# A change to a kernel

A Trainium2 kernel in Tile for eight cores. Each change is traced through the code before it is run; then its result is given, and at the end why.

## The inputs

From the reference program:

~~~python
D_MODEL = 1024
BATCH = 1
SEQ = 2048
DEPTH = 1
CHUNK = 64
HEAD_DIM = 64
N_HEADS_A = 8
N_HEADS_B = 8
D_A = N_HEADS_A * HEAD_DIM
D_B = N_HEADS_B * HEAD_DIM
D_MIX = D_A + D_B
N_LEFT_CHUNKS = 8
BAND_CHUNKS = N_LEFT_CHUNKS + 1
REL_CLIP = 128
Q_BLOCK = 128
D_FF = 2816
CONV_WIDTH = 3
LN_EPS = 1e-5
DEEPNORM_ALPHA = (2.0 * DEPTH) ** 0.25
DEEPNORM_BETA = (8.0 * DEPTH) ** -0.25
PROJ_COLS = 3 * D_A + N_HEADS_A + 3 * D_B
SPLITS = (D_A, 2 * D_A, 3 * D_A, 3 * D_A + N_HEADS_A,
          3 * D_A + N_HEADS_A + D_B, 3 * D_A + N_HEADS_A + 2 * D_B)
kernel_name = "hymba_style_fox_chunkband_convffn_deepnorm"
_drawn_inputs = setup_float32
def setup_float32(seed: int = 0) -> dict:
    key = jax.random.key(0)
    ks = jax.random.split(key, 16)
    f32 = jnp.float32
    x = jax.random.normal(ks[0], (BATCH, SEQ, D_MODEL), f32)
    col_scale = np.ones((PROJ_COLS,), np.float32)
    col_scale[2 * D_A:3 * D_A] = DEEPNORM_BETA
    col_scale[SPLITS[5]:] = DEEPNORM_BETA
    w_in = jax.random.normal(ks[1], (DEPTH, D_MODEL, PROJ_COLS), f32) * (D_MODEL ** -0.5) * jnp.asarray(col_scale)
    b_forget = jax.random.uniform(ks[2], (DEPTH, N_HEADS_A), f32, 2.0, 5.0)
    rel_bias = jax.random.normal(ks[3], (DEPTH, N_HEADS_B, 2 * REL_CLIP + 1), f32) * 0.5
    w_out = jax.random.normal(ks[4], (DEPTH, D_MIX, D_MODEL), f32) * (D_MIX ** -0.5) * DEEPNORM_BETA
    ln1_g = 1.0 + 0.05 * jax.random.normal(ks[5], (DEPTH, D_MODEL), f32)
    ln1_b = 0.02 * jax.random.normal(ks[6], (DEPTH, D_MODEL), f32)
    w_up = jax.random.normal(ks[7], (DEPTH, D_MODEL, 2 * D_FF), f32) * (D_MODEL ** -0.5)
    conv_w = jax.random.normal(ks[8], (DEPTH, CONV_WIDTH, 2 * D_FF), f32) * (CONV_WIDTH ** -0.5)
    conv_b = 0.02 * jax.random.normal(ks[9], (DEPTH, 2 * D_FF), f32)
    w_down = jax.random.normal(ks[10], (DEPTH, D_FF, D_MODEL), f32) * (D_FF ** -0.5) * DEEPNORM_BETA
    ln2_g = 1.0 + 0.05 * jax.random.normal(ks[11], (DEPTH, D_MODEL), f32)
    ln2_b = 0.02 * jax.random.normal(ks[12], (DEPTH, D_MODEL), f32)
    return {"x": x, "w_in": w_in, "b_forget": b_forget, "rel_bias": rel_bias, "w_out": w_out,
            "ln1_g": ln1_g, "ln1_b": ln1_b, "w_up": w_up, "conv_w": conv_w, "conv_b": conv_b,
            "w_down": w_down, "ln2_g": ln2_g, "ln2_b": ln2_b}
def setup_float32(seed=0):
    import zlib
    import numpy as np
    out = dict(_drawn_inputs(seed))
    spreads = {}
    factors = {'rel_bias': 7.119, 'conv_b': 6.395, 'ln2_b': 2.892}
    for name, (base, spread) in spreads.items():
        noise = np.random.default_rng([zlib.crc32(name.encode()), seed]).standard_normal(out[name].shape)
        drawn = base * np.exp(spread * noise) if base else spread * noise
        out[name] = __import__('jax').numpy.asarray(drawn.astype(out[name].dtype))
    for name, factor in factors.items():
        out[name] = (out[name] * factor).astype(out[name].dtype)
    return out
def setup_inputs():
    return {k: jnp.asarray(v).astype(jnp.bfloat16) for k, v in setup_float32(0).items()}
~~~

## The kernel

This version passes the check below.

~~~python
import math
import numpy as np
import concourse.bass as bass
import concourse.tile as tile
from concourse import mybir
from concourse.kernels.custom_comms.mesh import tile_mesh_allgather_device
F32 = mybir.dt.float32
BF = mybir.dt.bfloat16
I32 = mybir.dt.int32
AF = mybir.ActivationFunctionType
OP = mybir.AluOpType
ALPHA = 2.0 ** 0.25
EPS = 1e-5
GROUPS = [list(range(8))]
N_PAIR = 22
EARLY = 15
AXES = ("core_a", "core_b", "hbm")
def input_shard_spec():
    return {
        "rel_bias": (None, AXES, None),
        "b_forget": (None, AXES),
    }
def kernel(tc, ins, outs):
    nc = tc.nc
    x = ins["x"][0]
    w_in = ins["w_in"][0]
    w_out = ins["w_out"][0]
    w_up = ins["w_up"][0]
    w_down = ins["w_down"][0]
    out = outs[0][0]
    pid = nc.partition_id()
    KB = 1024
    pools = []
    def pool(**kw):
        p = tc.tile_pool(**kw)
        pools.append(p)
        return p.__enter__()
    man = pool(name="man", bufs=1)
    cst = pool(name="cst", bufs=1)
    wk = pool(name="wk", bufs=2)
    ps = pool(name="ps", bufs=1, space=bass.MemoryType.PSUM)
    xT = man.tile([128, 8, 2064], BF, name="xT", offset=0)
    wd_a = man.tile([128, 16, 1024], BF, name="wd_a", offset=0)
    wd_b = man.tile([128, 6, 1024], BF, name="wd_b", offset=33 * KB)
    base = 45 * KB
    QA = man.tile([128, 2048], BF, name="QA", offset=base)
    KA = man.tile([128, 2048], BF, name="KA", offset=base + 4 * KB)
    QB = man.tile([128, 2048], BF, name="QB", offset=base + 8 * KB)
    KBt = man.tile([128, 2048], BF, name="KBt", offset=base + 12 * KB)
    V = man.tile([128, 16, 130], BF, name="V", offset=base + 16 * KB)
    base_p = base + 20 * KB + 256
    n_p = 2
    PAs = [man.tile([128, 16, 128], BF, name=f"PA{i}", offset=base_p + i * 5376) for i in range(n_p)]
    PBs = [man.tile([128, 5, 128], BF, name=f"PB{i}", offset=base_p + i * 5376 + 4096) for i in range(n_p)]
    n_late = N_PAIR - EARLY
    late_bytes = n_late * 4 * KB
    end_p = max(base_p + n_p * 5376, base + late_bytes)
    wu_late = [
        man.tile([128, 8, 2, 128], BF, name=f"wul{i}", offset=base + i * 4 * KB) for i in range(n_late)
    ]
    off = (end_p + 31) // 32 * 32
    wo = man.tile([128, 8, 1024], BF, name="wo", offset=off)
    every = man.tile([128, 8, 1024], BF, name="every", offset=off)
    off += 16 * KB
    wu_early = man.tile([128, 8, 2, EARLY * 128], BF, name="wue", offset=off)
    off += EARLY * 4 * KB
    wq = man.tile([128, 8, 128], BF, name="wq", offset=off)
    wk_ = man.tile([128, 8, 128], BF, name="wk_", offset=off + 2 * KB)
    wv = man.tile([128, 8, 129], BF, name="wv", offset=off + 4 * KB)
    rT = man.tile([128, 8, 130], F32, name="rT", offset=off)
    r2s = [man.tile([128, 1024], F32, name=f"r2f{b}", offset=off) for b in range(2)]
    off += 6176
    ident = cst.tile([128, 128], BF, name="ident")
    nc.gpsimd.memset(ident[:], 0.0)
    nc.gpsimd.affine_select(ident[:], ident[:], pattern=[[-1, 128]], compare_op=OP.not_equal, fill=1.0,
                            base=0, channel_multiplier=1)
    tri = cst.tile([128, 128], F32, name="tri")
    nc.gpsimd.memset(tri[:], 1.0)
    nc.gpsimd.affine_select(tri[:], tri[:], pattern=[[1, 128]], compare_op=OP.is_ge, fill=0.0,
                            base=0, channel_multiplier=-1)
    onesf = cst.tile([128, 128], F32, name="onesf")
    nc.gpsimd.memset(onesf[:], 1.0)
    ones_m = cst.tile([128, 128], BF, name="ones_m")
    nc.gpsimd.memset(ones_m[:], 1.0 / 1024.0)
    def wslice(c0, n, reg_mult):
        return w_in[:, bass.ds(pid * reg_mult + c0, n)].rearrange("(k p) c -> p k c", p=128)
    nc.scalar.dma_start(wq[:, :, 0:64], wslice(0, 64, 64))
    nc.scalar.dma_start(wk_[:, :, 0:64], wslice(512, 64, 64))
    nc.scalar.dma_start(wq[:, :, 64:128], wslice(1544, 64, 64))
    nc.scalar.dma_start(wk_[:, :, 64:128], wslice(2056, 64, 64))
    nc.scalar.dma_start(wv[:, :, 0:64], wslice(1024, 64, 64))
    nc.scalar.dma_start(wv[:, :, 64:128], wslice(2568, 64, 64))
    nc.scalar.dma_start(wv[:, :, 128:129], wslice(1536, 1, 1))
    nc.vector.memset(xT[:, :, 0:16], 0.0)
    for h in range(2):
        for kk in range(8):
            nc.sync.dma_start(xT[:, kk, 16 + h * 1024:16 + (h + 1) * 1024],
                              x[h * 1024:(h + 1) * 1024, kk * 128:(kk + 1) * 128], transpose=True)
    bfg = cst.tile([128, 1], BF, name="bfg")
    nc.gpsimd.dma_start(bfg[:], ins["b_forget"][0:1, 0:1].broadcast_to([128, 1]))
    rb_row = cst.tile([1, 384], BF, name="rb_row")
    nc.gpsimd.dma_start(rb_row[:, 0:257], ins["rel_bias"][0])
    nc.gpsimd.tensor_copy(rb_row[:, 257:384], rb_row[:, 256:257].broadcast_to([1, 127]))
    rb_dram = nc.dram_tensor("rb_dram", [1, 384], BF)
    nc.gpsimd.dma_start(rb_dram[:, :], rb_row[:])
    bt_raw = cst.tile([128, 256], BF, name="bt_raw")
    rb_skew = nc.dram_tensor("rb_skew", [128, 400], BF)
    nc.gpsimd.dma_start(rb_skew[:, 0:384], rb_dram[:, :].broadcast_to([128, 384]))
    toep = bass.AP(rb_skew[:, :].tensor, 128, [[399, 128], [1, 256]])
    nc.gpsimd.dma_start(bt_raw[:], toep)
    c_far = cst.tile([128, 1], BF, name="c_far")
    nc.gpsimd.dma_start(c_far[:], ins["rel_bias"][0, 0:1, 256:257].broadcast_to([128, 1]))
    BT = cst.tile([128, 256], F32, name="BT")
    nc.vector.tensor_scalar(BT[:], bt_raw[:], c_far[:], None, OP.subtract)
    nc.vector.memset(BT[64:128, 0:64], -30000.0)
    cwr = cst.tile([44, 4, 128], BF, name="cwr")
    nc.gpsimd.dma_start(cwr[:, 0:3, :], ins["conv_w"][0].rearrange("j (t c) -> t j c", c=128))
    nc.gpsimd.dma_start(cwr[:, 3, :], ins["conv_b"][0].rearrange("(t c) -> t c", c=128))
    lnr = cst.tile([8, 2, 128], BF, name="lnr")
    nc.gpsimd.dma_start(lnr[:, 0, :], ins["ln1_g"][0].rearrange("(t c) -> t c", c=128))
    nc.gpsimd.dma_start(lnr[:, 1, :], ins["ln1_b"][0].rearrange("(t c) -> t c", c=128))
    g2 = cst.tile([128, 1024], BF, name="g2")
    b2 = cst.tile([128, 1024], BF, name="b2")
    nc.gpsimd.dma_start(g2[:], ins["ln2_g"][0:1, :].broadcast_to([128, 1024]))
    nc.gpsimd.dma_start(b2[:], ins["ln2_b"][0:1, :].broadcast_to([128, 1024]))
    msk_np = np.ones((8, 128), np.float32)
    msk_np[0] = 0.0
    msk_t = nc.inline_tensor(msk_np, name="halo_mask")
    hmask = cst.tile([128, 1], F32, name="hmask")
    nc.gpsimd.dma_start(hmask[:], msk_t[bass.ds(pid, 1), :].rearrange("a p -> p a"))
    big = []
    def load(dst, src):
        i = nc.sync.dma_start(dst, src)
        if len(big) >= 2:
            tc.add_manual_dep(i.ins, big[-2].ins.name,
                              mybir.DependencyInfo(mybir.DependencyClass.Sync, mybir.DependencyReason.DATA),
                              reason="pace")
        big.append(i)
    def load_up(f):
        for vg in range(2):
            c0 = vg * 2816 + f * 128
            src = w_up[:, c0:c0 + (256 if f < EARLY - 1 else 128)].rearrange("(k p) c -> p k c", p=128)
            if f < EARLY:
                load(wu_early[:, :, vg, f * 128:f * 128 + (256 if f < EARLY - 1 else 128)], src)
            else:
                load(wu_late[f - EARLY][:, :, vg, :], src)
    def load_down(f):
        t = wd_a[:, f:f + 2, :] if f < 16 else wd_b[:, f - 16:f - 14, :]
        load(t, w_down[f * 128:(f + 2) * 128, :].rearrange("(k p) c -> p k c", p=128))
    def load_weights():
        for c in range(2):
            for hh in range(2):
                load(wo[hh * 64:(hh + 1) * 64, :, c * 512:(c + 1) * 512],
                     w_out[hh * 512:(hh + 1) * 512, c * 512:(c + 1) * 512].rearrange("(r p) c -> p r c", p=64))
        for f in range(0, EARLY, 2):
            load_up(f)
            load_down(f)
        for f in range(16, 22, 2):
            load_down(f)
    cw_ps = ps.tile([128, 4, 64], BF, tag="o", bufs=2, name="cw_ps")
    for j in range(4):
        nc.tensor.transpose(cw_ps[:, j, 0:44], cwr[:, j, :], ident[0:44, 0:44])
    ln_ps = ps.tile([128, 2, 64], BF, tag="o", bufs=2, name="ln_ps")
    for j in range(2):
        nc.tensor.transpose(ln_ps[:, j, 0:8], lnr[:, j, :], ident[0:8, 0:8])
    cw = cst.tile([128, 4, 44], F32, name="cw")
    nc.vector.tensor_copy(cw[:], cw_ps[:, :, 0:44])
    ln1 = cst.tile([128, 2, 8], F32, name="ln1")
    nc.vector.tensor_copy(ln1[:], ln_ps[:, :, 0:8])
    nc.vector.memset(V[:, :, 64:65], 1.0)
    nc.vector.memset(V[:, :, 129:130], 1.0)
    nc.vector.memset(QB[0:64, :], 0.0)
    nc.vector.memset(QA[64:96, :], 1.0)
    nc.vector.memset(KA[64:96, :], 1.0)
    Fz = cst.tile([128, 16], F32, name="Fz")
    lf = cst.tile([128, 16], F32, name="lf")
    incl = cst.tile([128, 16], F32, name="incl")
    excl = cst.tile([128, 16], F32, name="excl")
    bff = cst.tile([128, 1], F32, name="bff")
    nc.vector.tensor_copy(bff[:], bfg[:])
    ones8 = cst.tile([128, 8], F32, name="ones8")
    nc.vector.memset(ones8[:], 1.0)
    cum3 = cst.tile([128, 2, 3, 8], BF, name="cum3")
    def proj(h):
        s_q = [ps.tile([128, 512], F32, tag="s", bufs=4, name=f"pq{h}{c}") for c in range(2)]
        s_k = [ps.tile([128, 512], F32, tag="s", bufs=4, name=f"pk{h}{c}") for c in range(2)]
        v_d = ps.tile([128, 2, 512], F32, tag="d", bufs=1, name=f"pvd{h}")
        v_o = ps.tile([128, 512], F32, tag="o", bufs=2, name=f"pvo{h}")
        def vdst(t):
            if t < 6:
                return v_d[:, t // 3, (t % 3) * 129:(t % 3) * 129 + 129]
            return v_o[:, (t - 6) * 129:(t - 6) * 129 + 129]
        for kk in range(8):
            for c in range(2):
                t0 = 16 + h * 1024 + c * 512
                nc.tensor.matmul(s_q[c][:], wq[:, kk, :], xT[:, kk, t0:t0 + 512], start=kk == 0, stop=kk == 7)
                nc.tensor.matmul(s_k[c][:], wk_[:, kk, :], xT[:, kk, t0:t0 + 512], start=kk == 0, stop=kk == 7)
            for t in range(8):
                t0 = 16 + h * 1024 + t * 128
                first_in_bank = t in (0, 3, 6)
                nc.tensor.matmul(vdst(t), xT[:, kk, t0:t0 + 128], wv[:, kk, :],
                                 start=(kk == 0 and first_in_bank), stop=kk == 7, skip_group_check=True)
        for c in range(2):
            cs = slice(h * 1024 + c * 512, h * 1024 + (c + 1) * 512)
            nc.scalar.activation(QA[0:64, cs], s_q[c][0:64, :], AF.Copy, scale=0.125)
            nc.vector.tensor_scalar(QB[64:128, cs], s_q[c][64:128, :], 0.125, None, OP.mult)
            nc.scalar.copy(KA[0:64, cs], s_k[c][0:64, :])
            nc.vector.tensor_copy(KBt[:, cs], s_k[c][:])
        for g in range(3):
            n = 3 if g < 2 else 2
            src = v_d[:, g, 0:387] if g < 2 else v_o[:, 0:258]
            src = src.rearrange("p (t c) -> p t c", c=129)
            t0 = h * 8 + g * 3
            for a in range(2):
                nc.vector.tensor_copy(V[:, t0:t0 + n, a * 65:a * 65 + 64], src[:, :, a * 64:a * 64 + 64])
            nc.vector.tensor_scalar(Fz[:, t0:t0 + n], src[:, :, 128], bff[:], None, OP.add)
    def cum_chain(h):
        hs = slice(h * 8, h * 8 + 8)
        ab = wk.tile([128, 8], F32, name="ab")
        nc.scalar.activation(ab[:], Fz[:, hs], AF.Abs)
        ex = wk.tile([128, 8], F32, name="ex")
        nc.scalar.activation(ex[:], ab[:], AF.Exp, scale=-1.0)
        lg = wk.tile([128, 8], F32, name="lg")
        nc.scalar.activation(lg[:], ex[:], AF.Ln, bias=1.0)
        nc.vector.scalar_tensor_tensor(lf[:, hs], Fz[:, hs], 0.0, lg[:], OP.min, OP.subtract)
        init = 0.0 if h == 0 else incl[:, 7:8]
        nc.vector.tensor_tensor_scan(incl[:, hs], ones8[:], lf[:, hs], init, OP.mult, OP.add)
        nc.vector.tensor_tensor(excl[:, hs], incl[:, hs], lf[:, hs], OP.subtract)
        c_ps = ps.tile([128, 8], F32, tag="o", bufs=2, name=f"c_ps{h}")
        nc.tensor.matmul(c_ps[:], tri[:], lf[:, hs], start=True, stop=False)
        nc.tensor.matmul(c_ps[:], onesf[:], excl[:, hs], start=False, stop=True)
        r0 = wk.tile([128, 8], F32, name="r0")
        nc.vector.tensor_copy(r0[:], c_ps[:])
        nc.vector.tensor_copy(cum3[:, h, 0, :], r0[:])
        r1 = wk.tile([128, 8], F32, name="r1")
        nc.vector.tensor_tensor(r1[:], r0[:], cum3[:, h, 0, :], OP.subtract)
        nc.vector.tensor_copy(cum3[:, h, 1, :], r1[:])
        r2 = wk.tile([128, 8], F32, name="r2")
        nc.vector.tensor_tensor(r2[:], r1[:], cum3[:, h, 1, :], OP.subtract)
        nc.vector.tensor_copy(cum3[:, h, 2, :], r2[:])
        t_ps = ps.tile([24, 128], BF, tag="o", bufs=2, name=f"t_ps{h}")
        nc.tensor.transpose(t_ps[:], cum3[:, h, :, :].rearrange("p a b -> p (a b)"), ident[:])
        cpos = wk.tile([24, 128], BF, name="cpos")
        cneg = wk.tile([24, 128], BF, name="cneg")
        nc.vector.tensor_copy(cpos[:], t_ps[:])
        nc.vector.tensor_scalar(cneg[:], t_ps[:], -1.0, None, OP.mult)
        for j in range(3):
            for dst, src, row in ((QA, cpos, 64 + j), (KA, cneg, 67 + j)):
                nc.gpsimd.dma_start(
                    dst[row:row + 1, h * 1024:(h + 1) * 1024].rearrange("o (t q) -> o t q", q=128),
                    src[j * 8:(j + 1) * 8, :])
    proj(0)
    cum_chain(0)
    proj(1)
    cum_chain(1)
    load_weights()
    xres = cst.tile([128, 8, 2, 130], BF, name="xres")
    for b in range(2):
        nc.vector.tensor_copy(xres[:, :, b, :], xT[:, :, bass.ds(pid * 128 + (b * 1024 + 14), 130)])
    ys = [cst.tile([128, 8, 130], BF, name=f"ys{b}") for b in range(2)]
    yr = [cst.tile([128, 8, 130], BF, name=f"yr{b}") for b in range(2)]
    nc.vector.memset(ys[0][:, 0, 0:2], 0.0)
    def attention(qt):
        q = slice(qt * 128, (qt + 1) * 128)
        PA = PAs[qt % n_p]
        PB = PBs[qt % n_p]
        for g in range(0, qt + 1, 4):
            n = min(4, qt + 1 - g)
            s = ps.tile([128, 512], F32, tag="s", bufs=4, name="sA")
            for i in range(n):
                kt = g + i
                nc.tensor.matmul(s[:, i * 128:(i + 1) * 128], KA[0:70, kt * 128:(kt + 1) * 128], QA[0:70, q],
                                 start=True, stop=True)
            nc.scalar.activation(PA[:, g:g + n, :].rearrange("p a b -> p (a b)"), s[:, 0:n * 128], AF.Exp)
        nc.gpsimd.affine_select(PA[:, qt, :], PA[:, qt, :], pattern=[[1, 128]], compare_op=OP.is_ge, fill=0.0,
                                base=0, channel_multiplier=-1)
        kts = [qt - i for i in range(5) if qt - i >= 0]
        s = ps.tile([128, 512], F32, tag="s", bufs=4, name="sB")
        near = kts[:2]
        for i, kt in enumerate(near):
            nc.tensor.matmul(s[:, i * 128:(i + 1) * 128], KBt[:, kt * 128:(kt + 1) * 128], QB[:, q],
                             start=True, stop=True)
        nn = len(near) * 128
        nc.vector.tensor_tensor(s[:, 0:nn], s[:, 0:nn], BT[:, 0:nn], OP.add)
        nc.scalar.activation(PB[:, 0:len(near), :].rearrange("p a b -> p (a b)"), s[:, 0:nn], AF.Exp)
        far = kts[2:]
        if far:
            s2 = ps.tile([128, 512], F32, tag="s", bufs=4, name="sB2")
            for i, kt in enumerate(far):
                nc.tensor.matmul(s2[:, i * 128:(i + 1) * 128], KBt[:, kt * 128:(kt + 1) * 128], QB[:, q],
                                 start=True, stop=True)
            nc.scalar.activation(PB[:, 2:2 + len(far), :].rearrange("p a b -> p (a b)"), s2[:, 0:len(far) * 128], AF.Exp)
        if len(kts) == 5:
            nc.gpsimd.memset(PB[0:64, 4, 64:128], 0.0)
        o = ps.tile([128, 2, 128], F32, tag="o", bufs=2, name="o")
        for kt in range(qt + 1):
            nc.tensor.matmul(o[:, 0, 0:65], PA[:, kt, :], V[:, kt, 0:65], start=kt == 0, stop=kt == qt)
        for i, kt in enumerate(kts):
            nc.tensor.matmul(o[:, 1, 0:65], PB[:, i, :], V[:, kt, 65:130], start=i == 0, stop=i == len(kts) - 1)
        rec = wk.tile([128, 2, 1], F32, name="rec")
        nc.vector.reciprocal(rec[:], o[:, :, 64:65])
        y = wk.tile([128, 2, 64], BF, name="y")
        nc.vector.tensor_tensor(y[:], o[:, :, 0:64], rec[:].broadcast_to([128, 2, 64]), OP.mult)
        yt = ps.tile([128, 128], BF, tag="o", bufs=2, name="yt")
        nc.tensor.transpose(yt[:], y[:].rearrange("p a b -> p (a b)"), ident[:])
        b, S = divmod(qt, 8)
        nc.vector.tensor_copy(ys[b][:, S, 2:130], yt[:])
        if qt < 15:
            b1, S1 = divmod(qt + 1, 8)
            nc.vector.tensor_copy(ys[b1][:, S1, 0:2], yt[:, 126:128])
    def exchange(b):
        with tc.collective(replica_groups=GROUPS, shared_outs=[yr[b][:]], sems=1) as cc:
            (recv,) = cc.sems
            inc = cc.remote_dma_broadcast_einops(yr[b][:], ys[b][:], remote_sem=recv,
                                                 rearrange="R p S f -> S p R f")
            cc.wait_inc(recv, inc, acquire=[yr[b][:]])
    def rsqrt(dst, v, shape):
        sh = wk.tile(shape, I32, name=f"rs_i{shape[1]}", bufs=1)
        nc.vector.tensor_scalar(sh[:], v.bitcast(I32), 1, None, OP.logical_shift_right)
        yi = wk.tile(shape, I32, name=f"rs_y{shape[1]}", bufs=1)
        nc.vector.tensor_scalar(yi[:], sh[:], -1.0, float(0x5F3759DF), OP.mult, OP.add)
        cur = yi[:].bitcast(F32)
        for it in range(3):
            a = wk.tile(shape, F32, name=f"rs_a{shape[1]}", bufs=1)
            nc.vector.tensor_tensor(a[:], cur, cur, OP.mult)
            nc.vector.scalar_tensor_tensor(a[:], a[:], -0.5, v, OP.mult, OP.mult)
            nxt = dst if it == 2 else wk.tile(shape, F32, name=f"rs_n{shape[1]}{it}", bufs=1)[:]
            nc.vector.scalar_tensor_tensor(nxt, a[:], 1.5, cur, OP.add, OP.mult)
            cur = nxt
    x1T = [cst.tile([128, 8, 130], BF, name=f"x1T{b}") for b in range(2)]
    x1k = [cst.tile([128, 1024], BF, name=f"x1k{b}") for b in range(2)]
    def outproj_ln(b):
        rbf = wk.tile([128, 8, 130], BF, tag="rbf", name="rbf", bufs=1)
        for g in range(3):
            n = 3 if g < 2 else 2
            op = ps.tile([128, 3, 130], F32, tag="o", bufs=2, name="op")
            for i in range(n):
                m = g * 3 + i
                for R in range(8):
                    nc.tensor.matmul(op[:, i, :], wo[:, R, m * 128:(m + 1) * 128], yr[b][:, R, :],
                                     start=R == 0, stop=R == 7)
            nc.vector.scalar_tensor_tensor(rT[:, g * 3:g * 3 + n, :], xres[:, g * 3:g * 3 + n, b, :], ALPHA,
                                           op[:, 0:n, :], OP.mult, OP.add)
            nc.scalar.copy(rbf[:, g * 3:g * 3 + n, :], rT[:, g * 3:g * 3 + n, :])
        mean = ps.tile([128, 130], F32, tag="o", bufs=2, name="mean")
        for m in range(8):
            nc.tensor.matmul(mean[:], ones_m[:], rbf[:, m, :], start=m == 0, stop=m == 7)
        sq = wk.tile([128, 8, 130], BF, tag="rbf", name="sq", bufs=1)
        nc.vector.tensor_tensor(rT[:], rT[:], mean[:].unsqueeze(1).broadcast_to([128, 8, 130]), OP.subtract)
        nc.scalar.activation(sq[:], rT[:], AF.Square)
        var = ps.tile([128, 130], F32, tag="o", bufs=2, name="var")
        for m in range(8):
            nc.tensor.matmul(var[:], ones_m[:], sq[:, m, :], start=m == 0, stop=m == 7)
        ve = wk.tile([128, 130], F32, name="ve", bufs=1)
        nc.vector.tensor_scalar(ve[:], var[:], EPS, None, OP.add)
        rstd = wk.tile([128, 130], F32, name="rstd", bufs=1)
        rsqrt(rstd[:], ve[:], [128, 130])
        nc.vector.tensor_tensor(rT[:], rT[:], rstd[:].unsqueeze(1).broadcast_to([128, 8, 130]), OP.mult)
        for m in range(8):
            if m % 2:
                nc.vector.tensor_scalar(x1T[b][:, m, :], rT[:, m, :], ln1[:, 0, m:m + 1], ln1[:, 1, m:m + 1],
                                        OP.mult, OP.add)
            else:
                nc.scalar.activation(x1T[b][:, m, :], rT[:, m, :], AF.Identity, scale=ln1[:, 0, m:m + 1],
                                     bias=ln1[:, 1, m:m + 1])
        if b == 0:
            nc.vector.tensor_scalar(x1T[b][:, :, 0:2], x1T[b][:, :, 0:2], hmask[:], None, OP.mult)
        xp = ps.tile([128, 1024], BF, tag="o", bufs=2, name="xp")
        for m in range(8):
            nc.tensor.transpose(xp[:, m * 128:(m + 1) * 128], x1T[b][:, m, 2:130], ident[:])
        nc.vector.tensor_copy(x1k[b][:], xp[:])
    def wup_tile(kk, vg, f):
        if f < EARLY:
            return wu_early[:, kk, vg, f * 128:(f + 1) * 128]
        return wu_late[f - EARLY][:, kk, vg, :]
    def wdn_tile(f, n):
        t = wd_a[:, f, :] if f < 16 else wd_b[:, f - 16, :]
        return t[:, n * 512:(n + 1) * 512]
    def load_late():
        for f in range(EARLY, N_PAIR):
            load_up(f)
    LAG = 3
    def ffn(b):
        acc = ps.tile([128, 2, 512], F32, tag="d", bufs=1, name=f"acc{b}")
        hs = {}
        def up(f):
            u = ps.tile([128, 2, 130], F32, tag="s", bufs=4, name="u")
            for vg in range(2):
                for kk in range(8):
                    nc.tensor.matmul(u[:, vg, :], wup_tile(kk, vg, f), x1T[b][:, kk, :], start=kk == 0, stop=kk == 7)
            t = wk.tile([128, 2, 128], F32, name="cv", bufs=3)
            for vg in range(2):
                ch = vg * 22 + f
                nc.scalar.activation(t[:, vg, :], u[:, vg, 2:130], AF.Identity, scale=cw[:, 2, ch:ch + 1],
                                     bias=cw[:, 3, ch:ch + 1])
                nc.vector.scalar_tensor_tensor(t[:, vg, :], u[:, vg, 1:129], cw[:, 1, ch:ch + 1], t[:, vg, :],
                                               OP.mult, OP.add)
                nc.vector.scalar_tensor_tensor(t[:, vg, :], u[:, vg, 0:128], cw[:, 0, ch:ch + 1], t[:, vg, :],
                                               OP.mult, OP.add)
            ge = wk.tile([128, 128], F32, name="ge", bufs=3)
            nc.scalar.activation(ge[:], t[:, 1, :], AF.Gelu_apprx_tanh)
            h = wk.tile([128, 128], BF, name="h", bufs=6)
            nc.vector.tensor_tensor(h[:], t[:, 0, :], ge[:], OP.mult)
            hs[f] = h
        def down(f):
            for n in range(2):
                nc.tensor.matmul(acc[:, n, :], hs[f][:], wdn_tile(f, n), start=f == 0, stop=f == N_PAIR - 1)
        for f in range(N_PAIR):
            up(f)
            if f >= LAG:
                down(f - LAG)
        for f in range(N_PAIR - LAG, N_PAIR):
            down(f)
        r2 = r2s[b]
        st = wk.tile([128, 2, 6], F32, name="st")
        for n in range(2):
            nc.vector.scalar_tensor_tensor(r2[:, n * 512:(n + 1) * 512], x1k[b][:, n * 512:(n + 1) * 512], ALPHA,
                                           acc[:, n, :], OP.mult, OP.add)
            nc.vector.bn_stats(st[:, n, :], r2[:, n * 512:(n + 1) * 512])
        mv = wk.tile([128, 2], F32, name="mv")
        nc.vector.bn_aggr(mv[:], st[:].rearrange("p a b -> p (a b)"))
        ve = wk.tile([128, 1], F32, name="ve2")
        nc.vector.tensor_scalar(ve[:], mv[:, 1:2], EPS, None, OP.add)
        rstd = wk.tile([128, 1], F32, name="rstd2")
        rsqrt(rstd[:], ve[:], [128, 1])
        ot = wk.tile([128, 1024], BF, name="ot", bufs=1)
        nc.vector.scalar_tensor_tensor(r2[:], r2[:], mv[:, 0:1], g2[:], OP.subtract, OP.mult)
        nc.vector.scalar_tensor_tensor(ot[:], r2[:], rstd[:], b2[:], OP.mult, OP.add)
        tile_mesh_allgather_device(tc, every[:], ot[:], "R p f -> S p R f", replica_groups=GROUPS)
        nc.sync.dma_start(out[b * 1024:(b + 1) * 1024, :].rearrange("(r p) f -> p r f", p=128), every[:])
    for qt in range(8):
        attention(qt)
    exchange(0)
    for qt in range(8, 16):
        attention(qt)
    exchange(1)
    load_late()
    outproj_ln(0)
    ffn(0)
    outproj_ln(1)
    ffn(1)
    for p in reversed(pools):
        p.__exit__(None, None, None)
~~~

## The check

Each version is built for the chip and then run in the instruction-level simulator with its race detector on. The run must end, and the outputs must be finite and agree with the reference within bounds. A version can fail by a data race, a semaphore race, a deadlock, NaN or inf, wrong values, a read of memory that it has not written, or a refusal by the build. The simulator fills memory that was never written with NaN and refuses most reads of bytes that still belong to an earlier tile. Tile gives a tile its slot at its first write; tiles of one tag take their slots in the order in which the code first writes them, while other ready work may be reordered; a deadlock over slots is found when the kernel is built.

## Change 1, to the kernel above

~~~diff
--- before.py
+++ after.py
@@ -13,7 +13,7 @@
 EPS = 1e-5
 GROUPS = [list(range(8))]
 N_PAIR = 22
-EARLY = 15
+EARLY = 12
 AXES = ("core_a", "core_b", "hbm")
 def input_shard_spec():
     return {
@@ -43,15 +43,17 @@
     wd_a = man.tile([128, 16, 1024], BF, name="wd_a", offset=0)
     wd_b = man.tile([128, 6, 1024], BF, name="wd_b", offset=33 * KB)
     base = 45 * KB
-    QA = man.tile([128, 2048], BF, name="QA", offset=base)
-    KA = man.tile([128, 2048], BF, name="KA", offset=base + 4 * KB)
-    QB = man.tile([128, 2048], BF, name="QB", offset=base + 8 * KB)
-    KBt = man.tile([128, 2048], BF, name="KBt", offset=base + 12 * KB)
-    V = man.tile([128, 16, 130], BF, name="V", offset=base + 16 * KB)
+    QAs = [man.tile([128, 512], BF, name=f"QA{i}", offset=base + i * KB) for i in range(4)]
+    KAs = [man.tile([128, 512], BF, name=f"KA{i}", offset=base + (4 + i) * KB) for i in range(4)]
+    QBs = [man.tile([128, 512], BF, name=f"QB{i}", offset=base + (8 + i) * KB) for i in range(4)]
+    KBs = [man.tile([128, 512], BF, name=f"KB{i}", offset=base + (12 + i) * KB) for i in range(4)]
+    Vs = [man.tile([128, 4, 130], BF, name=f"V{i}", offset=base + 16 * KB + i * 1056) for i in range(4)]
     base_p = base + 20 * KB + 256
-    n_p = 2
+    n_p = 4
     PAs = [man.tile([128, 16, 128], BF, name=f"PA{i}", offset=base_p + i * 5376) for i in range(n_p)]
     PBs = [man.tile([128, 5, 128], BF, name=f"PB{i}", offset=base_p + i * 5376 + 4096) for i in range(n_p)]
+    def tl(t4, i):
+        return t4[i // 4][:, (i % 4) * 128:(i % 4) * 128 + 128]
     n_late = N_PAIR - EARLY
     late_bytes = n_late * 4 * KB
     end_p = max(base_p + n_p * 5376, base + late_bytes)
@@ -167,53 +169,78 @@
     nc.vector.tensor_copy(cw[:], cw_ps[:, :, 0:44])
     ln1 = cst.tile([128, 2, 8], F32, name="ln1")
     nc.vector.tensor_copy(ln1[:], ln_ps[:, :, 0:8])
-    nc.vector.memset(V[:, :, 64:65], 1.0)
-    nc.vector.memset(V[:, :, 129:130], 1.0)
-    nc.vector.memset(QB[0:64, :], 0.0)
-    nc.vector.memset(QA[64:96, :], 1.0)
-    nc.vector.memset(KA[64:96, :], 1.0)
+    for i in range(4):
+        nc.gpsimd.memset(Vs[i][:, :, 64:65], 1.0)
+        nc.gpsimd.memset(Vs[i][:, :, 129:130], 1.0)
+        nc.gpsimd.memset(QBs[i][0:64, :], 0.0)
     Fz = cst.tile([128, 16], F32, name="Fz")
     lf = cst.tile([128, 16], F32, name="lf")
     incl = cst.tile([128, 16], F32, name="incl")
     excl = cst.tile([128, 16], F32, name="excl")
     bff = cst.tile([128, 1], F32, name="bff")
     nc.vector.tensor_copy(bff[:], bfg[:])
+    fq = cst.tile([128, 2, 70, 8], BF, name="fq")
+    nc.vector.memset(fq[:, 0, :, :], 0.0)
+    nc.vector.memset(fq[:, 0, 67:70, :], 1.0)
+    nc.vector.memset(fq[:, 1, :, :], 0.0)
+    nc.vector.memset(fq[:, 1, 64:67, :], -1.0)
+    nident = cst.tile([128, 128], BF, name="nident")
+    nc.vector.tensor_scalar(nident[:], ident[:], -1.0, None, OP.mult)
     ones8 = cst.tile([128, 8], F32, name="ones8")
     nc.vector.memset(ones8[:], 1.0)
-    cum3 = cst.tile([128, 2, 3, 8], BF, name="cum3")
-    def proj(h):
-        s_q = [ps.tile([128, 512], F32, tag="s", bufs=4, name=f"pq{h}{c}") for c in range(2)]
-        s_k = [ps.tile([128, 512], F32, tag="s", bufs=4, name=f"pk{h}{c}") for c in range(2)]
-        v_d = ps.tile([128, 2, 512], F32, tag="d", bufs=1, name=f"pvd{h}")
-        v_o = ps.tile([128, 512], F32, tag="o", bufs=2, name=f"pvo{h}")
-        def vdst(t):
-            if t < 6:
-                return v_d[:, t // 3, (t % 3) * 129:(t % 3) * 129 + 129]
-            return v_o[:, (t - 6) * 129:(t - 6) * 129 + 129]
+    def qk_mm(i, kk, dq, dk):
+        t0 = 16 + i * 512
+        nc.tensor.matmul(dq[:], wq[:, kk, :], xT[:, kk, t0:t0 + 512], start=kk == 0, stop=kk == 7)
+        nc.tensor.matmul(dk[:], wk_[:, kk, :], xT[:, kk, t0:t0 + 512], start=kk == 0, stop=kk == 7)
+    def v_mm(t, kk, dst, first):
+        t0 = 16 + t * 128
+        nc.tensor.matmul(dst, xT[:, kk, t0:t0 + 128], wv[:, kk, :], start=(kk == 0 and first), stop=kk == 7,
+                         skip_group_check=True)
+    def qk_out(i, dq, dk):
+        nc.scalar.activation(QAs[i][0:64, :], dq[0:64, :], AF.Copy, scale=0.125)
+        nc.vector.tensor_scalar(QBs[i][64:128, :], dq[64:128, :], 0.125, None, OP.mult)
+        nc.scalar.copy(KAs[i][0:64, :], dk[0:64, :])
+        nc.vector.tensor_copy(KBs[i][:], dk[:])
+    def v_out(t0, n, bank):
+        src = bank[:, 0:n * 129].rearrange("p (t c) -> p t c", c=129)
+        i, u = divmod(t0, 4)
+        m = min(n, 4 - u)
+        if m < n:
+            v_out_part(t0 + m, n - m, src[:, m:n, :])
+        v_out_part(t0, m, src[:, 0:m, :])
+    def v_out_part(t0, n, src):
+        i, u = divmod(t0, 4)
+        for a in range(2):
+            nc.vector.tensor_copy(Vs[i][:, u:u + n, a * 65:a * 65 + 64], src[:, :, a * 64:a * 64 + 64])
+        nc.vector.tensor_scalar(Fz[:, t0:t0 + n], src[:, :, 128], bff[:], None, OP.add)
+    def proj_first():
+        s_q = [ps.tile([128, 512], F32, tag="s", bufs=4, name=f"pq{c}") for c in range(2)]
+        s_k = [ps.tile([128, 512], F32, tag="s", bufs=4, name=f"pk{c}") for c in range(2)]
+        v_d = [ps.tile([128, 512], F32, tag="d", bufs=2, name=f"pv{c}") for c in range(2)]
+        v_d.append(ps.tile([128, 512], F32, tag="o", bufs=2, name="pv2"))
         for kk in range(8):
             for c in range(2):
-                t0 = 16 + h * 1024 + c * 512
-                nc.tensor.matmul(s_q[c][:], wq[:, kk, :], xT[:, kk, t0:t0 + 512], start=kk == 0, stop=kk == 7)
-                nc.tensor.matmul(s_k[c][:], wk_[:, kk, :], xT[:, kk, t0:t0 + 512], start=kk == 0, stop=kk == 7)
+                qk_mm(c, kk, s_q[c], s_k[c])
             for t in range(8):
-                t0 = 16 + h * 1024 + t * 128
-                first_in_bank = t in (0, 3, 6)
-                nc.tensor.matmul(vdst(t), xT[:, kk, t0:t0 + 128], wv[:, kk, :],
-                                 start=(kk == 0 and first_in_bank), stop=kk == 7, skip_group_check=True)
+                v_mm(t, kk, v_d[t // 3][:, (t % 3) * 129:(t % 3) * 129 + 129], t % 3 == 0)
+        for g in range(3):
+            v_out(g * 3, 3 if g < 2 else 2, v_d[g])
         for c in range(2):
-            cs = slice(h * 1024 + c * 512, h * 1024 + (c + 1) * 512)
-            nc.scalar.activation(QA[0:64, cs], s_q[c][0:64, :], AF.Copy, scale=0.125)
-            nc.vector.tensor_scalar(QB[64:128, cs], s_q[c][64:128, :], 0.125, None, OP.mult)
-            nc.scalar.copy(KA[0:64, cs], s_k[c][0:64, :])
-            nc.vector.tensor_copy(KBt[:, cs], s_k[c][:])
-        for g in range(3):
-            n = 3 if g < 2 else 2
-            src = v_d[:, g, 0:387] if g < 2 else v_o[:, 0:258]
-            src = src.rearrange("p (t c) -> p t c", c=129)
-            t0 = h * 8 + g * 3
-            for a in range(2):
-                nc.vector.tensor_copy(V[:, t0:t0 + n, a * 65:a * 65 + 64], src[:, :, a * 64:a * 64 + 64])
-            nc.vector.tensor_scalar(Fz[:, t0:t0 + n], src[:, :, 128], bff[:], None, OP.add)
+            qk_out(c, s_q[c], s_k[c])
+    def proj_quarter(i):
+        dq = ps.tile([128, 512], F32, tag="d", bufs=2, name=f"pq{i}")
+        dk = ps.tile([128, 512], F32, tag="d", bufs=2, name=f"pk{i}")
+        for kk in range(8):
+            qk_mm(i, kk, dq, dk)
+        qk_out(i, dq, dk)
+        v0 = ps.tile([128, 512], F32, tag="d", bufs=2, name=f"pva{i}")
+        v1 = ps.tile([128, 512], F32, tag="d", bufs=2, name=f"pvb{i}")
+        for kk in range(8):
+            for t in range(4):
+                dst = v0[:, t * 129:t * 129 + 129] if t < 3 else v1[:, 0:129]
+                v_mm(4 * i + t, kk, dst, t % 3 == 0)
+        v_out(4 * i, 3, v0)
+        v_out(4 * i + 3, 1, v1)
     def cum_chain(h):
         hs = slice(h * 8, h * 8 + 8)
         ab = wk.tile([128, 8], F32, name="ab")
@@ -231,37 +258,35 @@
         nc.tensor.matmul(c_ps[:], onesf[:], excl[:, hs], start=False, stop=True)
         r0 = wk.tile([128, 8], F32, name="r0")
         nc.vector.tensor_copy(r0[:], c_ps[:])
-        nc.vector.tensor_copy(cum3[:, h, 0, :], r0[:])
+        nc.vector.tensor_copy(fq[:, 0, 64, :], r0[:])
         r1 = wk.tile([128, 8], F32, name="r1")
-        nc.vector.tensor_tensor(r1[:], r0[:], cum3[:, h, 0, :], OP.subtract)
-        nc.vector.tensor_copy(cum3[:, h, 1, :], r1[:])
+        nc.vector.tensor_tensor(r1[:], r0[:], fq[:, 0, 64, :], OP.subtract)
+        nc.vector.tensor_copy(fq[:, 0, 65, :], r1[:])
         r2 = wk.tile([128, 8], F32, name="r2")
-        nc.vector.tensor_tensor(r2[:], r1[:], cum3[:, h, 1, :], OP.subtract)
-        nc.vector.tensor_copy(cum3[:, h, 2, :], r2[:])
-        t_ps = ps.tile([24, 128], BF, tag="o", bufs=2, name=f"t_ps{h}")
-        nc.tensor.transpose(t_ps[:], cum3[:, h, :, :].rearrange("p a b -> p (a b)"), ident[:])
-        cpos = wk.tile([24, 128], BF, name="cpos")
-        cneg = wk.tile([24, 128], BF, name="cneg")
-        nc.vector.tensor_copy(cpos[:], t_ps[:])
-        nc.vector.tensor_scalar(cneg[:], t_ps[:], -1.0, None, OP.mult)
-        for j in range(3):
-            for dst, src, row in ((QA, cpos, 64 + j), (KA, cneg, 67 + j)):
-                nc.gpsimd.dma_start(
-                    dst[row:row + 1, h * 1024:(h + 1) * 1024].rearrange("o (t q) -> o t q", q=128),
-                    src[j * 8:(j + 1) * 8, :])
-    proj(0)
-    cum_chain(0)
-    proj(1)
-    cum_chain(1)
-    load_weights()
+        nc.vector.tensor_tensor(r2[:], r1[:], fq[:, 0, 65, :], OP.subtract)
+        nc.vector.tensor_copy(fq[:, 0, 66, :], r2[:])
+        nc.gpsimd.tensor_copy(fq[:, 1, 67:70, :], fq[:, 0, 64:67, :])
+        for c in range(2):
+            i = 2 * h + c
+            for a, dst, idn in ((0, QAs[i], ident), (1, KAs[i], nident)):
+                aug = ps.tile([128, 512], F32, tag="o", bufs=2, name=f"aug{i}{a}")
+                for t in range(4):
+                    nc.tensor.matmul(aug[0:70, t * 128:(t + 1) * 128], fq[:, a, :, c * 4 + t], idn[:],
+                                     start=True, stop=True)
+                if a == 0:
+                    nc.vector.tensor_copy(dst[64:70, :], aug[64:70, :])
+                else:
+                    nc.scalar.copy(dst[64:70, :], aug[64:70, :])
     xres = cst.tile([128, 8, 2, 130], BF, name="xres")
-    for b in range(2):
-        nc.vector.tensor_copy(xres[:, :, b, :], xT[:, :, bass.ds(pid * 128 + (b * 1024 + 14), 130)])
+    def take_residual(b):
+        nc.gpsimd.tensor_copy(xres[:, :, b, :], xT[:, :, bass.ds(pid * 128 + (b * 1024 + 14), 130)])
     ys = [cst.tile([128, 8, 130], BF, name=f"ys{b}") for b in range(2)]
     yr = [cst.tile([128, 8, 130], BF, name=f"yr{b}") for b in range(2)]
     nc.vector.memset(ys[0][:, 0, 0:2], 0.0)
+    recs = [cst.tile([128, 8, 2], F32, name=f"recs{b}") for b in range(2)]
     def attention(qt):
-        q = slice(qt * 128, (qt + 1) * 128)
+        qa = tl(QAs, qt)
+        qb = tl(QBs, qt)
         PA = PAs[qt % n_p]
         PB = PBs[qt % n_p]
         for g in range(0, qt + 1, 4):
@@ -269,7 +294,7 @@
             s = ps.tile([128, 512], F32, tag="s", bufs=4, name="sA")
             for i in range(n):
                 kt = g + i
-                nc.tensor.matmul(s[:, i * 128:(i + 1) * 128], KA[0:70, kt * 128:(kt + 1) * 128], QA[0:70, q],
+                nc.tensor.matmul(s[:, i * 128:(i + 1) * 128], tl(KAs, kt)[0:70, :], qa[0:70, :],
                                  start=True, stop=True)
             nc.scalar.activation(PA[:, g:g + n, :].rearrange("p a b -> p (a b)"), s[:, 0:n * 128], AF.Exp)
         nc.gpsimd.affine_select(PA[:, qt, :], PA[:, qt, :], pattern=[[1, 128]], compare_op=OP.is_ge, fill=0.0,
@@ -278,7 +303,7 @@
         s = ps.tile([128, 512], F32, tag="s", bufs=4, name="sB")
         near = kts[:2]
         for i, kt in enumerate(near):
-            nc.tensor.matmul(s[:, i * 128:(i + 1) * 128], KBt[:, kt * 128:(kt + 1) * 128], QB[:, q],
+            nc.tensor.matmul(s[:, i * 128:(i + 1) * 128], tl(KBs, kt), qb,
                              start=True, stop=True)
         nn = len(near) * 128
         nc.vector.tensor_tensor(s[:, 0:nn], s[:, 0:nn], BT[:, 0:nn], OP.add)
@@ -287,23 +312,23 @@
         if far:
             s2 = ps.tile([128, 512], F32, tag="s", bufs=4, name="sB2")
             for i, kt in enumerate(far):
-                nc.tensor.matmul(s2[:, i * 128:(i + 1) * 128], KBt[:, kt * 128:(kt + 1) * 128], QB[:, q],
+                nc.tensor.matmul(s2[:, i * 128:(i + 1) * 128], tl(KBs, kt), qb,
                                  start=True, stop=True)
             nc.scalar.activation(PB[:, 2:2 + len(far), :].rearrange("p a b -> p (a b)"), s2[:, 0:len(far) * 128], AF.Exp)
         if len(kts) == 5:
             nc.gpsimd.memset(PB[0:64, 4, 64:128], 0.0)
         o = ps.tile([128, 2, 128], F32, tag="o", bufs=2, name="o")
         for kt in range(qt + 1):
-            nc.tensor.matmul(o[:, 0, 0:65], PA[:, kt, :], V[:, kt, 0:65], start=kt == 0, stop=kt == qt)
+            nc.tensor.matmul(o[:, 0, 0:65], PA[:, kt, :], Vs[kt // 4][:, kt % 4, 0:65], start=kt == 0, stop=kt == qt)
         for i, kt in enumerate(kts):
-            nc.tensor.matmul(o[:, 1, 0:65], PB[:, i, :], V[:, kt, 65:130], start=i == 0, stop=i == len(kts) - 1)
-        rec = wk.tile([128, 2, 1], F32, name="rec")
-        nc.vector.reciprocal(rec[:], o[:, :, 64:65])
+            nc.tensor.matmul(o[:, 1, 0:65], PB[:, i, :], Vs[kt // 4][:, kt % 4, 65:130], start=i == 0, stop=i == len(kts) - 1)
+        b, S = divmod(qt, 8)
+        rec = recs[b][:, S, :].unsqueeze(2)
+        nc.vector.reciprocal(rec, o[:, :, 64:65])
         y = wk.tile([128, 2, 64], BF, name="y")
-        nc.vector.tensor_tensor(y[:], o[:, :, 0:64], rec[:].broadcast_to([128, 2, 64]), OP.mult)
+        nc.vector.tensor_tensor(y[:], o[:, :, 0:64], rec.broadcast_to([128, 2, 64]), OP.mult)
         yt = ps.tile([128, 128], BF, tag="o", bufs=2, name="yt")
         nc.tensor.transpose(yt[:], y[:].rearrange("p a b -> p (a b)"), ident[:])
-        b, S = divmod(qt, 8)
         nc.vector.tensor_copy(ys[b][:, S, 2:130], yt[:])
         if qt < 15:
             b1, S1 = divmod(qt + 1, 8)
@@ -381,7 +406,7 @@
             load_up(f)
     LAG = 3
     def ffn(b):
-        acc = ps.tile([128, 2, 512], F32, tag="d", bufs=1, name=f"acc{b}")
+        acc = [ps.tile([128, 512], F32, tag="d", bufs=2, name=f"acc{b}{n}") for n in range(2)]
         hs = {}
         def up(f):
             u = ps.tile([128, 2, 130], F32, tag="s", bufs=4, name="u")
@@ -404,8 +429,10 @@
             hs[f] = h
         def down(f):
             for n in range(2):
-                nc.tensor.matmul(acc[:, n, :], hs[f][:], wdn_tile(f, n), start=f == 0, stop=f == N_PAIR - 1)
+                nc.tensor.matmul(acc[n][:], hs[f][:], wdn_tile(f, n), start=f == 0, stop=f == N_PAIR - 1)
         for f in range(N_PAIR):
+            if b == 0 and f == 11:
+                outproj_ln(1)
             up(f)
             if f >= LAG:
                 down(f - LAG)
@@ -415,7 +442,7 @@
         st = wk.tile([128, 2, 6], F32, name="st")
         for n in range(2):
             nc.vector.scalar_tensor_tensor(r2[:, n * 512:(n + 1) * 512], x1k[b][:, n * 512:(n + 1) * 512], ALPHA,
-                                           acc[:, n, :], OP.mult, OP.add)
+                                           acc[n][:], OP.mult, OP.add)
             nc.vector.bn_stats(st[:, n, :], r2[:, n * 512:(n + 1) * 512])
         mv = wk.tile([128, 2], F32, name="mv")
         nc.vector.bn_aggr(mv[:], st[:].rearrange("p a b -> p (a b)"))
@@ -428,16 +455,25 @@
         nc.vector.scalar_tensor_tensor(ot[:], r2[:], rstd[:], b2[:], OP.mult, OP.add)
         tile_mesh_allgather_device(tc, every[:], ot[:], "R p f -> S p R f", replica_groups=GROUPS)
         nc.sync.dma_start(out[b * 1024:(b + 1) * 1024, :].rearrange("(r p) f -> p r f", p=128), every[:])
+    proj_first()
+    cum_chain(0)
+    load_weights()
     for qt in range(8):
         attention(qt)
+    take_residual(0)
+    proj_quarter(2)
+    proj_quarter(3)
+    cum_chain(1)
+    take_residual(1)
     exchange(0)
-    for qt in range(8, 16):
+    for qt in range(8, 13):
+        attention(qt)
+    outproj_ln(0)
+    for qt in range(13, 16):
         attention(qt)
     exchange(1)
     load_late()
-    outproj_ln(0)
     ffn(0)
-    outproj_ln(1)
     ffn(1)
     for p in reversed(pools):
         p.__exit__(None, None, None)
~~~

### Trace

1. Hunks in order.
 - `EARLY` goes from 15 to 12.
 - Q, K and V become four tiles each (`QAs`, `KAs`, `QBs`, `KBs`, `Vs`), `n_p` becomes 4, and `tl` picks a 128-column block.
 - Memsets of V and QB move to GpSimd. The memsets of rows 64:96 in QA and KA go. `fq` [128,2,70,8] and `nident` arrive and `cum3` goes.
 - `proj(h)` becomes `proj_first` plus `proj_quarter(i)`. Tag "d" becomes two one-bank slots.
 - `cum_chain` builds rows 64:70 by matmul into tag "o" instead of by DMAs. The residual copy moves to GpSimd.
 - `attention` indexes the split tiles, and its reciprocals go to `recs`.
 - `ffn` has `acc` as two tiles, with `outproj_ln(1)` inserted at f == 11 of `ffn(0)`.
 - The tail order is new: `load_weights()` comes before quarters 2 and 3, and `outproj_ln(0)` follows attention(12).

2. Manual layout. `base` = 46080. Each V tile holds 4*130*2 = 1040 B on a stride of 1056. The last ends at 16384 + 3168 + 1040 = 20592 past base, under the 20736 at which `base_p` = 66816 sits. The PA/PB area ends at 66816 + 4*5376 = 88320. The late weights end at 46080 + 10*4096 = 87040. `off` = 88320, `wo` ends at 104704, `wue` (12*4096) at 153856, and the last area at 160032. The old end was 77568 + 16384 + 61440 + 6176 = 161568, so `man` shrinks by 1536 B.

3. Pool growth. `fq` adds 2240 B, `nident` 256 and `recs` 128, while `cum3` gives back 96. In `wk`, `cpos`, `cneg` and `rec` give back about 1088. Together with step 2 the total is about 96 B below the passing version, so space is not the fault.

4. PSUM. Tags: "s" 4, "d" 2 one-bank slots, "o" 2, eight banks in all. `proj_first` takes 4 of "s", 2 of "d" and 1 of "o". `proj_quarter` takes dq and dk, then v0 and v1 after `qk_out` has read the first pair. `v0` packs three 129-column groups (387 of 512 columns), with start only at t == 0, kk == 0. Groups t=1 and t=2 find cleared bits and overwrite, which the Trainium skill's PSUM page gives as a valid idiom. `v1` starts at t=3, since 3 % 3 == 0. No cycle over "d" appears.

5. Splitting in `v_out`. For t0=3, n=3: i=0, u=3, m=1, so two tiles go to `v_out_part(4, 2, ...)` and one to tile 3. For t0=6, n=2: u=2, m=2, one part. For quarter 2: `v_out(8,3)` and `v_out(11,1)`, both inside tile 2. All sixteen V blocks and `Fz` columns are written before their reads.

6. Augmented rows. Does every row 64:70 get its value? For a=0, `fq` rows 64:67 carry the cumulative parts and 67:70 carry 1, so the product with `ident` gives cum, cum, cum, 1, 1, 1. For a=1, rows 64:67 are -1 and 67:70 copy the parts. `nident` turns them into 1, 1, 1, -cum, -cum, -cum. Output is `aug[0:70, ...]`, with columns 0:512 in one bank. The four start=True matmuls use disjoint columns and nothing accumulates across them. The copies start at partition 64 and cover six rows, matching the `[0:70]` reads. Values agree with the old DMAs.

7. For h=1, `fq` columns are overwritten after the h=0 matmuls have read them. That is an ordinary WAR within one tile, which Tile orders. `incl[:, 7:8]` carries over from h=0.

8. Do the early `load_weights()` calls trample `xT`? `wd_a` sits at offset 0 over `xT`, and quarters 2 and 3 plus `take_residual` read `xT` afterwards in code order. A tile's release depends on all its accessors, so the first `wd_a` write waits for those reads. The passing code relied on this: `load_weights()` stood before the `xres` copies of `xT`, and `every` is written in `ffn(0)` over `wo`, which `outproj_ln(1)` reads later. The waiting DMA holds the sync queue, but attention 0..7, the quarters and the chain need nothing loaded behind it. No cycle is visible here.

9. Which weight tiles are actually loaded under `EARLY = 12`? The loop is `for f in range(0, EARLY, 2): load_up(f); load_down(f)`, untouched by the diff. Trips: f = 0, 2, 4, 6, 8, 10. Each `load_up` is 256 wide (f < 11). The last fills `wu_early` columns 1280:1536, exactly the 12*128 available. `load_late` does f = 12..21 with 128 columns into `wu_late[0..9]`. The up weights are complete.

10. Down weights in the same loop: `load_down(f)` writes `wd_a[:, f:f + 2, :]`, so f = 0..10 writes rows 0..11. The second loop `for f in range(16, 22, 2)` writes `wd_b` 0..5. With EARLY 15 the first loop ran to f = 14 and covered rows 12..15. Now `load_down(12)` and `load_down(14)` are called nowhere. Does another line write `wd_a[:, 12:16, :]`? `load_late` calls only `load_up(f)`, and no added line mentions `wd_a` or `load_down`. The question stays open to the reader side.

11. Reader: `down(f)` runs for f = 0..21, and `wdn_tile` takes `wd_a[:, f, :]` for f < 16. At up-loop f = 15, `down(12)` reads `wd_a` row 12, bytes 24576..26623 per partition. Rows 12..15 span 24576..32767, inside `xT` (8*2064*2 = 33024 B). Those bytes were last written as `xT` activations and never under the name `wd_a`. So the matmul reads bytes that still belong to an earlier tile, in `ffn(0)` on every core and on every schedule.

12. Remaining places. `outproj_ln(1)` at f == 11 uses tag "o" and `rT`, and needs `yr[1]` from `exchange(1)`, issued before `ffn(0)`. `r2s[0]` follows the release of `rT`, as before. `acc[n]` keeps both "d" slots until `ffn(0)` ends, and `outproj_ln(1)` does not use "d". GpSimd's new work touches SBUF only. Nothing here fails earlier.

13. Weighing. The missing down-weight loads are certain and independent of timing. The layout, PSUM tags, augmented rows and reordered release of `xT` closed on printed lines. Were the read let through, the result would be finite wrong values, but the check refuses such a read first. The forecast is a refused read of `wd_a` rows 12..15, first met at `down(12)`.

Verdict before the run: it reads memory that it has not written, or goes out of bounds (chance of passing: 3 in 100).

### Result

The version read memory that it had not written, or went out of bounds.

~~~text
concourse.bass_interp.WorkerFailure: Worker process crashed during simulation: 1 (exit code 1), 2 (exit code 1), 3 (exit code 1), 4 (exit code 1), 5 (exit code 1), 6 (exit code 1), 7 (exit code 1), 8 (exit code 1)
Worker 1 raised RuntimeError: Attempt to read data for sbuf tensor wd_a_114 (id: 7) accessed memory that's potentially conflicting with
- xT_113 (line 42, id: 6)
(The other workers' errors are in this exception's `raised`, and on stderr.)
~~~

## Trying a fix

Steps 10 and 11 found it: `wd_a_114` (id 7) is read in rows 12 to 15, whose bytes still belong to `xT_113` (id 6, line 42), on workers 1 to 8. The second down loop must start at `EARLY`, now 12, to load pairs 12 and 14.

~~~diff
--- before.py
+++ after.py
@@ -158,5 +158,5 @@
             load_up(f)
             load_down(f)
-        for f in range(16, 22, 2):
+        for f in range(EARLY, 22, 2):
             load_down(f)
     cw_ps = ps.tile([128, 4, 64], BF, tag="o", bufs=2, name="cw_ps")
~~~

The loops now call `load_down` for 0 to 10 and then 12 to 20, so all 16 rows of `wd_a` and 6 of `wd_b` are written once, before `down` reads them. No byte of space is added. The two extra DMAs join the paced chain ahead of `load_late` and wait only for `xT`, whose last readers need no later load. What remains is a fault in the reordered phases that the refused read hid. Chance of passing: 87 in 100.

The patched version passed the check.

The run confirms the missing `w_down` loads as the fault, with nothing hidden behind it; a chip was not tried. The patch cures it and gives up nothing. "must start at `EARLY`" is too strong: 12 also serves, and an odd `EARLY` breaks the loop. "wait only for `xT`" is false: `load` adds the pace wait. The read is printed for worker 1 alone, and without rows.

## Why change 1 failed

The deciding rule comes from the message and the check: most reads of bytes that still belong to an earlier tile are refused, this one among them. That rows 12 to 15 are never loaded as weights comes from the code. Before the change, the trips f = 12 and 14 of the first loop protected them.

A chip would be harmed too: by the code, `down(12)` to `down(15)` would multiply by old activations instead of `w_down`, with no error needed. This was not run.

The trace in hindsight. The forecast was right. Step 10 decided it by running the unchanged loops under the new constant, and step 11 placed the unloaded rows inside `xT`; both hold. The result settles the doubt left open at the end of step 10. The build also finished and simulation began, so neither a space refusal nor a slot deadlock occurred. The patched version passed with `load_weights()` still ahead of quarters 2 and 3, which bears out step 8. Step 13's remark on finite wrong values if the read were let through was not run, and `down(12)` as first reader is likely, not shown.

To carry over. When a constant that splits one set of loads is changed, run every loop bounded by it for each tensor it also loads, here `w_down` beside `w_up`, and compare the rows written with the rows read. A neighbouring loop with a literal start such as 16 can leave a gap.
